# A change to a kernel

A Trainium2 kernel in raw Bass. Each change is traced through the code before it is run; then its result is given, and at the end why.

## The inputs

From the reference program:

~~~python
D_MODEL = 2048
BATCH = 1
SEQ = 256
DEPTH = 1
GMLP_CHUNK = 128
GMLP_GROUPS = 4
GMLP_GROUP_DIM = 128
GMLP_WIDTH = GMLP_GROUPS * GMLP_GROUP_DIM
DN_HEADS = 8
DN_HEAD_DIM = 128
DN_WIDTH = DN_HEADS * DN_HEAD_DIM
DN_CONV = 4
DN_CHUNK = 64
XA_HEADS = 4
XA_HEAD_DIM = 128
XA_WIDTH = XA_HEADS * XA_HEAD_DIM
N_MEM = 256
MIX_WIDTH = GMLP_WIDTH + DN_WIDTH + XA_WIDTH
EPS = 1e-6
SEG_WIDTHS = (GMLP_WIDTH, GMLP_WIDTH, GMLP_WIDTH,
              DN_WIDTH, DN_WIDTH, DN_WIDTH, DN_WIDTH, DN_HEADS, DN_HEADS,
              XA_WIDTH, XA_WIDTH)
IN_WIDTH = sum(SEG_WIDTHS)
SPLIT_POINTS = tuple(sum(SEG_WIDTHS[:i + 1]) for i in range(len(SEG_WIDTHS) - 1))
CHUNK = 64
Q_BLOCK = 2 * CHUNK
HEAD_DIM = 128
SB_HEADS = 8
FOX_HEADS = 8
SB_WIDTH = SB_HEADS * HEAD_DIM
FOX_WIDTH = FOX_HEADS * HEAD_DIM
IN_SPLITS = [SB_WIDTH, SB_WIDTH, SB_WIDTH,
             FOX_WIDTH, FOX_WIDTH, FOX_WIDTH,
             FOX_HEADS,
             D_MODEL, D_MODEL]
PEER_HEADS = 8
def setup_inputs(seed=0):
    out = dict(first_inputs(seed))
    for name, value in second_inputs(seed + 1).items():
        if name != "x":
            out[name + "_2"] = value
    return out
def setup_inputs(seed=0):
    import zlib
    import numpy as np
    out = dict(_drawn_inputs(seed))
    spreads = {}
    factors = {'mem_norm_g': 4.917,
     'norm_mix_gain_2': 2.681,
     'norm_final_gain_2': 7.358,
     'norm_ffn_gain_2': 4.768}
    for name, (base, spread) in spreads.items():
        noise = np.random.default_rng([zlib.crc32(name.encode()), seed]).standard_normal(out[name].shape)
        drawn = base * np.exp(spread * noise) if base else spread * noise
        out[name] = __import__('jax').numpy.asarray(drawn.astype(out[name].dtype))
    for name, factor in factors.items():
        out[name] = (out[name] * factor).astype(out[name].dtype)
    return out
~~~

## The kernel

This version passes the check below. Parts that the changes do not touch are left out, as marked.

~~~python
import concourse.bass as bass
from concourse import mybir
from concourse.alu_op_type import AluOpType as ALU
from contextlib import ExitStack
F32 = mybir.dt.float32
F32R = mybir.dt.float32r
U32 = mybir.dt.uint32
ACT = mybir.ActivationFunctionType
AX = mybir.AxisListType.X
P = 128
D = 2048
KT = D // P
S = 256
TT = S // P
EPS = 1e-6
SCALE = float(P) ** -0.5
NEG_INF = -1e30
DN_HEADS = 8
HEADS = 8
XA_HEADS = 4
GROUPS = 4
CHUNK = 64
CHUNKS = S // CHUNK
LEVELS = 6
TAPS = 4
TOPK = 16
RING = 4
HALF = KT // 2
ONEHOTS = 16
GATE_GROUPS = (1, 1, 2) * 4
KV_UNITS, IN_UNITS, OUT_UNITS, IN2_UNITS, BR_UNITS = 8, 52, KT, 80, KT // 2 * 2
EXPERT_CHUNKS = 8
CHUNK_UNITS = 2 * KT
U_KV = 0
U_IN = U_KV + KV_UNITS
U_OUT = U_IN + IN_UNITS
U_IN2 = U_OUT + OUT_UNITS
U_BR = U_IN2 + IN2_UNITS
U_OUT2 = U_BR + BR_UNITS
U_Q = U_OUT2 + OUT_UNITS
U_EXP = U_Q + OUT_UNITS
U_END = U_EXP + EXPERT_CHUNKS * CHUNK_UNITS
AHEAD = 3
IDENT, ONES, TRI_LE, TRI_LT, TRI_GT, C64_LE, C64_GT, IOTA, LEVEL0 = range(9)
NCONST = LEVEL0 + LEVELS
G_MEM, G_LN, G_FINAL, G_MIX, G_FFN, G_OUT = range(6)
def shape_constants():
    import numpy as np
    a, b = np.arange(P)[:, None], np.arange(P)[None, :]
    same = (a // CHUNK) == (b // CHUNK)
    rows = [a == b, a >= 0 * b, a <= b, a < b, a > b, same & (a <= b), same & (a > b), 0 * a + b]
    for lev in range(LEVELS):
        s = 1 << lev
        rows.append((a // (2 * s) == b // (2 * s)) & (a // s < b // s))
    return np.ascontiguousarray(np.stack([(r + 0 * b).astype(np.float32) for r in rows], 1))
def expert_order():
    order = [("up", e) for e in range(AHEAD)] + [("down", 0)]
    for e in range(AHEAD, EXPERT_CHUNKS):
        order += [("up", e), ("down", e - AHEAD + 1)]
    return order + [("down", e) for e in range(EXPERT_CHUNKS - AHEAD + 1, EXPERT_CHUNKS)]
ORDER = expert_order()
def first_unit(kind, e):
    return U_EXP + KT * ORDER.index((kind, e))
class Chain:
    def __init__(self, eng, sem):
        self.eng, self.sem, self.n, self.steps = eng, sem, 0, 0
    def __call__(self, ins):
        ins.then_inc(self.sem, 1)
        self.n = self.n + 1
        self.steps += 1
        self.eng.wait_ge(self.sem, self.n)
    def loop(self, start, end, per, body):
        base, s0 = self.n, self.steps
        with self.eng.Fori(start, end) as i:
            self.n = i * per + (base - start * per)
            body(i)
        assert self.steps - s0 == per, (self.steps - s0, per)
        self.n = base + (end - start) * per
def program(nc, ap, out, g_dram):
    ctx = ExitStack()
    with ctx:
        base = [16512]
        def at(name, shape, off, dt=F32):
            return nc.alloc_sbuf_tensor_at(name, shape, dt, offset=off)
        def take(nbytes):
            off = base[0]
            base[0] += (nbytes + 31) // 32 * 32
            assert base[0] <= 229344, base[0]
            return off
        def sem(name):
            return ctx.enter_context(nc.semaphore(name))
        K = 1024
        raw = at("raw", [P, RING, KT, P], take(32 * K))
        X = at("X", [P, KT, S], take(16 * K))
# ... lines 95 to 112 left out
        A = lambda k: o_A + int(k * K)
        def c(n):
            return cst[:, n, :]
        ab_bias, a_log, f_bias, eps = small[:, 16:32], small[:, 32:40], small[:, 40:48], small[:, 9:10]
        ident = c(IDENT)
        ones = c(ONES)
        mixed = at("mixed", [P, KT, S], A(0))
        qkv = at("qkv", [P, 24, S], A(16))
# ... lines 121 to 134 left out
        wst = at("wst", [P, GROUPS, P], o_T + 10 * K)
        bs_row = at("bs_row", [1, GROUPS * P], o_T + 12 * K)
        kbg = at("kbg", [P, 16, P], o_hi)
        kd = at("kd", [P, 16, P], o_hi + 8 * K)
        at_ = at("at_", [P, 16, P], o_lo)
        ait = at("ait", [P, 16, P], o_lo + 8 * K)
        pt = at("pt", [P, 16, P], o_T)
        qt = at("qt", [P, 16, P], o_T + 8 * K)
        dec = at("dec", [P, 16, P], A(40))
        xt = at("xt", [P, 16, P], A(56))
        expr = at("expr", [P, 8, S], A(48))
        st = [at("st0", [P, 8, P], A(48)), at("st1", [P, 8, P], A(56))]
        vn = at("vn", [P, 8, P], A(52))
        odn = at("odn", [P, 8, S], o_lo)
        odn_sq = at("odn_sq", [P, 8, S], o_T)
        odn_rs = at("odn_rs", [P, 8, S], A(40))
        vb = at("vb", [P, 16, P], A(32))
        kcd = at("kcd", [P, 16, P], A(24))
        sm = A(64.5)
        nx = at("nx", [P, 16], sm)
        rs = at("rs", [P, 16], sm + 64)
        gbt = at("gbt", [P, TT, 2, 8], sm + 128)
        gcol = at("gcol", [P, TT, 2, 8], sm + 256)
        ecol = at("ecol", [P, TT, 2, 8], sm + 384)
        bex = at("bex", [P, TT, 8], sm + 512)
# ... lines 160 to 162 left out
        egl = at("egl", [P, 8, CHUNKS], sm + 640 + 2 * K)
# ... lines 164 to 209 left out
        banks = ctx.enter_context(nc.psum_tensor("banks", [P, 8, 512], F32))
        unit_ps = banks[:, 0:2, :]
        ps = banks[:, 2:8, :]
        psf = ps.rearrange("p b n -> p (b n)")
# ... lines 214 to 225 left out
        def sg(name):
            if name not in signals:
                signals[name] = sem(name)
            return signals[name]
        def gated(e):
            up = hid_upper if e < EXPERT_CHUNKS - 2 else (xhi, xlo)[e % 2]
            return up, hid_lower[e % 3]
        GH = HEADS // 2
        SCORES = GH * 3 * P
        at_banks = (ps_a, ps_b)
        za_g = [za[:].rearrange("p h n -> p (h n)")[:, g * SCORES:(g + 1) * SCORES] for g in range(2)]
        zb_g = [zb[:].rearrange("p h n -> p (h n)")[:, g * SCORES:(g + 1) * SCORES] for g in range(2)]
        def pq(g):
            two = banks[:, 6:8, :] if g % 2 == 0 else banks[:, 0:2, :]
            return two[:, 0, :], two[:, 1, :]
        block = ctx.enter_context(nc.Block())
        @block.sync
        def _(sp):
            for q in range(4):
                sp.dma_start(mem_in[:, 4 * q:4 * q + 4, :], ap["mem"][:, 4 * q:4 * q + 4, :]).then_inc(mem_ld[q], 16)
            sp.dma_start(cst[:], ap["consts"]).then_inc(cst_in, 16)
            sp.dma_start(gains[:], ap["gains"]).then_inc(cst_in, 16)
            sp.dma_start(cw[:], ap["conv"]).then_inc(cst_in, 16)
            sp.dma_start(wab[:], ap["w_abf"]).then_inc(cst_in, 16)
            sp.dma_start(small[:, 0:1], ap["dn_g"]).then_inc(cst_in, 16)
# ... lines 251 to 253 left out
            def load(src, u0, i, j):
                lead = i * 8 + (2 * (u0 + j) - 6)
                if not (isinstance(lead, int) and lead <= 0):
                    sp.wait_ge(lo_ready, lead)
                n = i * RING + j
                sp.dma_start(raw[:, j, :, :].rearrange("p k m -> p (k m)"),
                             src[bass.ds(n, 1)].rearrange("a p n -> p (a n)")).then_inc(raw_in[j], 16)
            def stream(src, n, u0, first=0):
                with sp.Fori(first, n // RING) as i:
                    for j in range(RING):
                        load(src, u0, i, j)
# ... lines 265 to 283 left out
        def _(pool):
            def lower(u0, u1):
                with pool.Fori(u0 // RING, u1 // RING) as i:
                    for j in range(RING):
                        for h in range(2):
                            s = (2 * j + h) % 4
                            pool.wait_ge(hi_ready, i * 8 + (2 * j + h + 1))
                            pool.tensor_tensor(wlo[:, s, :, :], raw[:, j, h * HALF:(h + 1) * HALF, :],
                                               whi[:, s, :, :].bitcast(F32), ALU.subtract).then_inc(lo_ready, 1)
            lower(0, U_OUT)
            pool.wait_ge(sg("exp_row"), 1)
            pool.wait_ge(sg("qk"), 1)
            pool.tensor_tensor(qkv[:, 0:8, :], qkv[:, 0:8, :], expr[:], ALU.mult).then_inc(sg("q_decayed"), 1)
            lower(U_OUT, U_END)
        @block.scalar
        def _(act):
            step = Chain(act, a_chain)
            def conv_unit(i, u0, d):
                j = d % RING
                act.wait_ge(raw_in[j], i * 16 + 16 * ((u0 + d) // RING + 1))
                for h in range(2):
                    lead = i * 8 + (2 * (u0 + d) + h - 3)
                    if not (isinstance(i, int) and lead <= 0):
                        act.wait_ge(pe_half, lead)
                    act.activation(whi[:, (2 * j + h) % 4, :, :], raw[:, j, h * HALF:(h + 1) * HALF, :],
                                   ACT.Copy).then_inc(hi_ready, 1)
            def segment(u0, n, body=None, first=False, after=None):
                def run(i):
                    for j in range(RING):
                        if u0 + j + 1 < U_END or not isinstance(i, int):
                            conv_unit(i, u0, j + 1)
                        if body:
                            body(i, j, u0)
                        if after and j in after:
                            after[j]()
# ... lines 319 to 325 left out
            def into(dst, func):
                def body(i, j, u0):
                    act.wait_ge(pe_half, i * 8 + (2 * (u0 + j) + 2))
                    act.activation(dst[:, bass.ds(i * RING + j, 1), :], unit_ps[:, j % 2:j % 2 + 1, 0:S], func
                                   ).then_inc(evac[j % 2], 1)
                return body
            def wait_units(u):
                act.wait_ge(evac[0], u // 2)
                act.wait_ge(evac[1], u // 2)
            def norm_squares(n, src, ready):
                for q in range(4):
                    act.wait_ge(*ready[q])
                    act.activation(T16[:, 4 * q:4 * q + 4, :], src[:, 4 * q:4 * q + 4, :], ACT.Square).then_inc(norm_sq, 1)
            def residual_segment(n, u0):
                segment(u0, 8)
                for q in range(4):
                    act.wait_ge(evac[0], (u0 + 4 * q + 4) // 2)
                    act.wait_ge(evac[1], (u0 + 4 * q + 4) // 2)
                    act.activation(T16[:, 4 * q:4 * q + 4, :], X[:, 4 * q:4 * q + 4, :], ACT.Square).then_inc(norm_sq, 1)
                    if q < 1 or (q < 2 and u0 + KT < U_END):
                        segment(u0 + 8 + 4 * q, 4)
                    elif q == 1:
                        segment(u0 + 12, 4, after={})
            def rsqrt_of(dst, sums, n):
                step(act.activation(dst, sums, ACT.Ln, scale=1.0 / n, bias=eps))
                return act.activation(dst, dst, ACT.Exp, scale=-0.5)
            def norm_root(n):
                act.wait_ge(norm_sum, n + 1)
                if n == 0:
                    act.wait_ge(sg("eps_set"), 1)
                rsqrt_of(rstd[:], psf[:, 0:S], D).then_inc(norm_std, 1)
            def upper(ready, src=T16):
                for q in range(4):
                    act.wait_ge(*ready[q])
                    act.activation(xhi[:, 4 * q:4 * q + 4, :], src[:, 4 * q:4 * q + 4, :], ACT.Copy).then_inc(lin_hi, 1)
            norm_squares(0, mem_in, [(mem_ld[q], 16) for q in range(4)])
            act.wait_ge(cst_in, 16 * 7)
            act.activation(wab_hi[:], wab[:], ACT.Copy).then_inc(sg("wab_hi"), 1)
            conv_unit(0, 0, 0)
            norm_root(0)
# ... lines 366 to 390 left out
            def centred_squares():
                act.wait_ge(sg("ln_centred"), 1)
                act.activation(vsq[:], gv[:], ACT.Square).then_inc(sg("ln_sq"), 1)
            segment(U_IN + 24, 4, into(mixed[:, 8:12, :], ACT.Silu), after={1: centred_squares})
            def exp_sums():
                act.wait_ge(sg("gcol_in"), 1)
                act.activation(ecol[:], gcol[:], ACT.Exp).then_inc(sg("ecol"), 1)
            def layer_std():
                act.wait_ge(sg("ln_sqsum"), 1)
                rsqrt_of(rstd[:], psf[:, 1536:1536 + S], GROUPS * P).then_inc(sg("ln_std"), 1)
            def head_squares(w):
                if w == 0:
                    act.wait_ge(sg("sgu"), 1)
                act.activation(qk_sq[:], qkv[:, 8 * w:8 * w + 8, :], ACT.Square).then_inc(sg("qk_sq"), 1)
            def head_norms(w):
                act.wait_ge(sg("qk_ss"), w + 1)
                if w:
                    act.wait_ge(sg("qk_scaled"), w)
                rsqrt_of(qk_rs[:].rearrange("p h n -> p (h n)"), ps_a, 1).then_inc(sg("qk_rs"), 1)
            def conv_quad(i, after={}):
                for j in range(RING):
                    conv_unit(i, U_IN + 28, j + 1)
                    if i or j:
                        n = i * RING + j - 1
                        act.wait_ge(evac[n % 2], (U_IN + 28 + n) // 2 + 1)
                        act.activation(qkv[:, bass.ds(i * RING + (j - 1), 1), :], ycv[:, (j + 1) % 2:(j + 1) % 2 + 1, :], ACT.Silu
                                       ).then_inc(conv_used, 1)
                    if j in after:
                        after[j]()
# ... lines 420 to 425 left out
            act.wait_ge(evac[1], U_OUT // 2)
            act.activation(qkv[:, 23, :], ycv[:, 1, :], ACT.Silu).then_inc(conv_used, 1)
            act.wait_ge(sg("dec_arg"), 16)
            act.activation(expr[:].rearrange("p h n -> p (h n)"), ps_a, ACT.Exp).then_inc(sg("exp_row"), 1)
            act.activation(dec[:], dec[:], ACT.Exp).then_inc(sg("dec_exp"), 1)
            act.wait_ge(sg("k_t"), 1)
            act.wait_ge(sg("kbg"), 2)
            for n in range(16):
                h, t = n // 2, n % 2
                act.activation(kd[:, n, :], ps_b[:, n * P:(n + 1) * P], ACT.Copy, scale=ecol[:, t, 1, h:h + 1]).then_inc(sg("kd"), 1)
            act.wait_ge(sg("v_dt"), 1)
            for n in range(16):
                h, t = n // 2, n % 2
                act.activation(vb[:, n, :], ps_b[:, n * P:(n + 1) * P], ACT.Copy, scale=gbt[:, t, 1, h:h + 1]).then_inc(sg("vb"), 1)
            for g in range(4):
                act.wait_ge(sg("inv_p0"), g + 1)
                act.activation(pt[:, 4 * g:4 * g + 4, :].rearrange("p a n -> p (a n)"), ps[:, g, :], ACT.Copy
                               ).then_inc(sg("inv_upd"), 1)
            with act.Fori(1, LEVELS) as lev:
                for g in range(4):
                    act.wait_ge(sg("inv_x"), lev * 4 + (g - 3))
                    act.activation(xt[:, 4 * g:4 * g + 4, :].rearrange("p a n -> p (a n)"), ps[:, g, :], ACT.Copy
                                   ).then_inc(sg("inv_xc"), 1)
            act.wait_ge(sg("kcd_mm"), 1)
            act.activation(kcd[:].rearrange("p a n -> p (a n)"), psf[:, 0:2048], ACT.Copy, scale=-1.0).then_inc(sg("kcd"), 1)
            for cch in range(CHUNKS):
                cols = slice(cch * CHUNK, (cch + 1) * CHUNK)
                act.wait_ge(sg("odn_ss"), cch + 1)
                rsqrt_of(odn_rs[:, :, cols], ps[:, 5, :].rearrange("p (h n) -> p h n", h=8), P).then_inc(sg("odn_rs"), 1)
            upper([(sg("mixed_done"), 1)] + [(sg("mixed_done"), CHUNKS)] * 3, mixed)
            residual_segment(2, U_OUT)
            norm_root(2)
            norm_squares(3, X, [(sg("x2_done"), q + 1) for q in range(4)])
            norm_root(3)
            upper([(lin_src, 8 + q + 1) for q in range(4)])
            segment(U_IN2, 16, into(sga, ACT.Sigmoid))
            segment(U_IN2 + 16, 16, into(sgb, ACT.Sigmoid))
            act.wait_ge(sg("f_in"), 1)
            step(act.activation(fl[:], fcol[:], ACT.Abs))
            step(act.activation(fl[:], fl[:], ACT.Exp, scale=-1.0))
            act.activation(fl[:], fl[:], ACT.Ln, bias=1.0).then_inc(sg("f_ln"), 1)
# ... lines 467 to 481 left out
            for g in range(2):
                act.wait_ge(sg("fx_pt_mm"), g + 1)
                act.activation(zb_g[g], at_banks[g][:, 0:SCORES], ACT.Copy).then_inc(sg("fx_pt"), 1)
            upper([(sg("sb_done"), 1), (sg("sb_done"), 2), (sg("fx_done"), 1), (sg("fx_done"), 2)])
            segment(U_BR, BR_UNITS)
# ... lines 487 to 491 left out
            def gather(g16):
                b = g16 % 2
                if g16 >= 2:
                    act.wait_ge(sg(f"gate_store{b}"), g16 // 2 * 16)
                for q in range(4):
                    act.wait_ge(sg("gate_mm"), g16 * 16 + (4 * q + 4))
                    act.activation(gst[:, b, :, 4 * q:4 * q + 4].rearrange("p e t -> p t e"),
                                   ps[:, q, :].rearrange("p (t e) -> p t e", t=4), ACT.Copy).then_inc(sg("gate_out"), 1)
                act.wait_ge(sg("gate_out"), g16 * 4 + 4)
                act.dma_start(g_dram[g16],
                              gst[:, b, :, :].rearrange("p e t -> p (e t)")).then_inc(sg(f"gate_store{b}"), 16)
            def load_gates(e):
                if e:
                    act.wait_ge(sg("gates_used"), 4 * e)
                else:
                    for b in range(2):
                        act.wait_ge(sg(f"gate_store{b}"), 8 * 16)
                act.dma_start(gch[:], g_dram[:, :, e * (KT * 16):(e + 1) * (KT * 16)].rearrange("g p n -> p g n")
                              ).then_inc(sg("gate_in"), 16)
            def exp_gates():
                act.wait_ge(sg("gate_arg"), 1)
                g3 = picks[:, :, 2, :]
                act.activation(g3, g3, ACT.Exp).then_inc(sg("gate_exp"), 1)
# ... lines 515 to 556 left out
        def _(dve):
            step = Chain(dve, v_chain)
            def norm(n, src, gain, dst, low=None, done=None):
                dve.wait_ge(norm_std, n + 1)
                for k in range(KT):
                    ins = dve.scalar_tensor_tensor(dst[:, k, :], src[:, k, :], gains[:, gain, k:k + 1], rstd[:],
                                                   ALU.mult, ALU.mult)
                    if k % 4 == 3:
                        ins.then_inc(lin_src if done is None else done, 1)
                    if done is None and k == 11:
                        lower_half(low, 0)
                if done is None:
                    lower_half(low, 1)
            def lower_half(n, half, src=T16):
                for q in (2 * half, 2 * half + 1):
                    dve.wait_ge(lin_hi, 4 * n + q + 1)
                    dve.tensor_tensor(xlo[:, 4 * q:4 * q + 4, :], src[:, 4 * q:4 * q + 4, :],
                                      xhi[:, 4 * q:4 * q + 4, :].bitcast(F32), ALU.subtract).then_inc((lin_lo, lin_lo2)[half], 1)
            def lower(n, src=T16):
                lower_half(n, 0, src)
                lower_half(n, 1, src)
            def segment(u0, n, body):
                with dve.Fori(0, n // RING) as i:
                    for j in range(RING):
                        dve.wait_ge(pe_half, i * 8 + (2 * (u0 + j) + 2))
                        body(i, j).then_inc(evac[j % 2], 1)
            def blk(t, i, j):
                return t[:, bass.ds(i * RING + j, 1), :]
            def into(dst, scale=None):
                def body(i, j):
                    src = unit_ps[:, j % 2:j % 2 + 1, 0:S]
                    if scale is None:
                        return dve.tensor_copy(blk(dst, i, j), src)
                    return dve.tensor_scalar(blk(dst, i, j), src, scale, None, ALU.mult)
                return body
            def add_to_x(i, j):
                return dve.tensor_tensor(blk(X, i, j), unit_ps[:, j % 2:j % 2 + 1, 0:S], blk(X, i, j), ALU.add)
# ... lines 594 to 612 left out
            dve.tensor_tensor(gbt[:].rearrange("p a b h -> p a (b h)"), psf[:, S:S + 32].rearrange("p (a n) -> p a n", a=TT),
                              ab_bias.unsqueeze(1).broadcast_to([P, TT, 16]), ALU.add).then_inc(sg("ab_in"), 1)
            f3 = lambda t: t[:].rearrange("p a n -> p (a n)")
            sc4 = psf[:, 1024:3072].rearrange("p (n m) -> p n m", m=S)
            dve.wait_ge(sg("xa_scores"), 1)
            dve.tensor_reduce(nx[:, 0:8], sc4, AX, ALU.max, negate=True).then_inc(sg("xa_max"), 1)
            dve.wait_ge(sg("softplus"), 1)
            g_ = gbt[:, :, 0, :]
# ... lines 621 to 639 left out
            def conv(i):
                for j in range(RING):
# ... lines 642 to 648 left out
                    for late in range(1, TAPS):
# ... lines 650 to 652 left out
                        else:
                            ins.then_inc(evac[j % 2], 1)
            def scale_heads(w):
                t = qkv[:, 8 * w:8 * w + 8, :]
                dve.wait_ge(sg("qk_rs"), w + 1)
                dve.scalar_tensor_tensor(t, qk_rs[:], (SCALE, 1.0)[w], t, ALU.mult, ALU.mult).then_inc(sg("qk_scaled"), 1)
# ... lines 659 to 663 left out
            for g in range(GROUPS):
                ins = dve.tensor_scalar(gv[:, g, :], gv[:, g, :], small[:, 1 + g:2 + g], small[:, 5 + g:6 + g], ALU.mult, ALU.add)
            ins.then_inc(sg("ln_out"), 1)
            conv(1)
            dve.wait_ge(sg("v_t"), 1)
# ... lines 669 to 685 left out
                    dve.tensor_scalar(dec[:, 2 * h + t, :], ps_a[:, h * S + t * P:h * S + (t + 1) * P],
                                      gcol[:, t, 0, h:h + 1], 0.0, ALU.subtract, ALU.min).then_inc(sg("dec_arg"), 1)
            dve.wait_ge(sg("k_t"), 1)
            for t in range(TT):
                dve.tensor_tensor(v4(kbg)[:, :, t, :], pk[:, :, t, :], bex[:, t, :].unsqueeze(2).broadcast_to([P, 8, P]), ALU.mult).then_inc(sg("kbg"), 1)
            dve.wait_ge(sg("dec_exp"), 1)
            step(dve.tensor_tensor(dec[:], dec[:], c(C64_LE).unsqueeze(1).broadcast_to([P, 16, P]), ALU.mult))
            dve.wait_ge(sg("kk"), 1)
            dve.tensor_tensor(f3(at_), ps_a, f3(dec), ALU.mult).then_inc(sg("kk_out"), 1)
            dve.wait_ge(sg("qk"), 1)
            dve.tensor_tensor(f3(ait), ps_a, f3(dec), ALU.mult).then_inc(sg("qk_out"), 1)
            dve.wait_ge(sg("exp_row"), 1)
            step(dve.tensor_copy(egl[:], expr[:].rearrange("p h (c n) -> p h c n", n=CHUNK)[:, :, :, CHUNK - 1]))
            dve.wait_ge(sg("beta_bc"), 1)
            dve.wait_ge(sg("kk_out"), 1)
            four = lambda t, g: t[:, 4 * g:4 * g + 4, :]
            flat4 = lambda t, g: four(t, g).rearrange("p a n -> p (a n)")
            for g in range(4):
                step(dve.tensor_tensor(flat4(at_, g), ps_b[:, g * 512:(g + 1) * 512], flat4(at_, g), ALU.mult))
                step(dve.tensor_tensor(four(dec, g), four(at_, g), c(LEVEL0).unsqueeze(1).broadcast_to([P, 4, P]), ALU.mult))
                dve.tensor_tensor(four(qt, g), ident.unsqueeze(1).broadcast_to([P, 4, P]), four(dec, g), ALU.subtract).then_inc(sg("inv_q0"), 1)
            dve.wait_ge(sg("inv_q0"), 4)
            for g in range(4):
                dve.tensor_tensor(four(dec, g), four(at_, g), c(LEVEL0 + 1).unsqueeze(1).broadcast_to([P, 4, P]), ALU.mult).then_inc(sg("inv_a"), 1)
            def level(lev, last=False):
                if not last:
                    for g in range(4):
                        m = cst[:, bass.ds(lev + (LEVEL0 + 1), 1), :].broadcast_to([P, 4, P])
                        dve.wait_ge(sg("inv_x"), lev * 4 + (g - 3))
                        dve.tensor_tensor(four(dec, g), four(at_, g), m, ALU.mult).then_inc(sg("inv_a"), 1)
                for g in range(4):
                    dve.wait_ge(sg("inv_pq"), lev * 4 + (g - 3))
                    step(dve.tensor_tensor(flat4(pt, g), flat4(pt, g), pq(g)[0], ALU.subtract))
                    dve.tensor_tensor(flat4(qt, g), flat4(qt, g), pq(g)[1], ALU.subtract).then_inc(sg("inv_upd"), 1)
            step.loop(1, LEVELS - 1, 4, level)
            level(LEVELS - 1, last=True)
            def finish(cch):
                cols = slice(cch * CHUNK, (cch + 1) * CHUNK)
                o, gate = odn[:, :, cols], mixed[:, 4:12, cols]
                dve.wait_ge(sg("odn_rs"), cch + 1)
                step(dve.scalar_tensor_tensor(o, o, small[:, 0:1], odn_rs[:, :, cols], ALU.mult, ALU.mult))
                dve.tensor_tensor(gate, gate, o, ALU.mult).then_inc(sg("mixed_done"), 1)
            for cch in range(CHUNKS):
                po = CHUNK * (cch % 2)
                pr = slice(po, po + CHUNK)
                dve.wait_ge(sg("vnew_mm"), cch + 1)
                dve.tensor_copy(vn[pr].rearrange("p h n -> p (h n)"), psf[pr, 0:1024]).then_inc(sg("vnew"), 1)
                if cch < CHUNKS - 1:
                    dve.wait_ge(sg("ds_mm"), cch + 1)
                    if cch == 0:
                        dve.tensor_copy(st[1][:].rearrange("p h n -> p (h n)"), psf[:, 1536:2560]).then_inc(sg("state"), 1)
                    else:
                        for h in range(8):
                            ins = dve.scalar_tensor_tensor(st[(cch + 1) % 2][:, h, :], st[cch % 2][:, h, :], egl[:, h, cch:cch + 1],
                                                           psf[:, 1536 + h * P:1536 + (h + 1) * P], ALU.mult, ALU.add)
                        ins.then_inc(sg("state"), 1)
                if cch:
                    finish(cch - 1)
                dve.wait_ge(sg("o_mm"), cch + 1)
                o_, sq = (t[:, :, cch * CHUNK:(cch + 1) * CHUNK] for t in (odn, odn_sq))
                dve.tensor_copy(o_, ps[:, 2, :].rearrange("p (h n) -> p h n", h=8)).then_inc(sg("o_out"), 1)
                dve.wait_ge(sg("o_out"), cch + 1)
                dve.tensor_tensor(sq, o_, o_, ALU.mult).then_inc(sg("odn_sq"), 1)
            finish(CHUNKS - 1)
            dve.wait_ge(sg("mixed_done"), CHUNKS)
            lower(2, mixed)
            segment(U_OUT, OUT_UNITS, add_to_x)
            norm(2, X, G_FINAL, X, done=sg("x2_done"))
            dve.wait_ge(sg("x2_done"), 4)
            norm(3, X, G_MIX, T16, 3)
            dve.wait_ge(lin_lo2, 8)
            dve.wait_ge(sg("f_mm"), 1)
            dve.tensor_copy(f8[:], psf[0:8, 0:S]).then_inc(sg("f_row"), 1)
            dve.wait_ge(sg("f_t"), 1)
            dve.tensor_tensor(fcol[:], psf[:, S:S + 16].rearrange("p (a n) -> p a n", a=TT),
                              f_bias.unsqueeze(1).broadcast_to([P, TT, 8]), ALU.add).then_inc(sg("f_in"), 1)
            dve.wait_ge(sg("f_ln"), 1)
            dve.scalar_tensor_tensor(fcol[:], fcol[:], 0.0, fl[:], ALU.min, ALU.subtract).then_inc(sg("f_col"), 1)
# ... lines 764 to 787 left out
            def keep_values(g, moved, kept):
                dve.wait_ge(moved, g + 1)
                dve.tensor_copy(values(g), at_banks[g][:, 0:GH * S]).then_inc(kept, 1)
# ... lines 791 to 801 left out
            for g in range(2):
# ... lines 803 to 808 left out
                step(dve.tensor_reduce(nfx[:, n:n + GH], l0(fa), AX, ALU.max, negate=True))
                dve.tensor_reduce(nfx[:, n + GH:n + 2 * GH], l1(fa), AX, ALU.max, negate=True).then_inc(sg("fx_max"), 1)
            for g in range(2):
                n = 2 * GH * g
# ... lines 813 to 824 left out
            with dve.Fori(0, BR_UNITS // 2) as i:
# ... lines 826 to 831 left out
                dve.wait_ge(evac[1], i + (U_BR // 2 + 1))
                dve.tensor_tensor(ga, ga, gb, ALU.add).then_inc(sg("merged"), 1)
            lower(5, sga)
            segment(U_OUT2, OUT_UNITS, add_to_x)
# ... lines 836 to 838 left out
            def top16(vals, idx, src):
                work = rest[:, 0:src.shape[-1]]
                step(dve.max(vals[:, 0:8], src))
                step(dve.max_index(idx[:, 0:8], vals[:, 0:8], src))
                step(dve.match_replace(work, vals[:, 0:8], src, -3.0e38))
                step(dve.max(vals[:, 8:16], work))
                step(dve.max_index(idx[:, 8:16], vals[:, 8:16], work))
            scf = sc[:].rearrange("p t a n -> p (t a n)")
            for n in range(8):
                dve.wait_ge(sg("key_scores"), n + 1)
                dve.tensor_copy(scf[:, n * 512:(n + 1) * 512], ps[:, n % 6, :]).then_inc(sg("key_out"), 1)
            dve.wait_ge(sg("key_out"), 8)
            heads = lambda t: t.rearrange("p (h k) -> p h k", h=8)
# ... lines 852 to 891 left out
            def onehots(g16):
                for b8 in range(0, ONEHOTS, 8):
                    if not isinstance(g16, int):
                        dve.wait_ge(sg("gate_mm"), g16 * ONEHOTS + (b8 + 8 - ONEHOTS))
                    row = sel[:, 1:2, bass.ds(g16 * ONEHOTS + b8, 8)].rearrange("p a n -> p (a n)")
                    dve.tensor_tensor(oh2[:, b8:b8 + 8, :], c(IOTA).unsqueeze(1).broadcast_to([P, 8, P]),
                                      row.unsqueeze(2).broadcast_to([P, 8, P]), ALU.is_equal).then_inc(sg("oh2"), 1)
                    for b in range(b8, b8 + 8):
                        col = lambda a: sel[:, a, bass.ds(g16 * ONEHOTS + b, 1)]
                        dve.tensor_scalar(oh1[:, b, :], c(IOTA), col(0), col(2), ALU.is_equal, ALU.mult).then_inc(sg("oh"), 1)
# ... lines 902 to 937 left out
        def _(pe):
            def mm(o, lhsT, rhs, start=True, stop=True, **k):
                return nc.tensor.matmul(o, lhsT, rhs, start=start, stop=stop, **k)
# ... lines 941 to 963 left out
            def segment(u0, n, paired=False, hi=xhi, lo=xlo, ready=None):
                first = int(ready is not None)
                for j in range(2 * first):
                    unit_body(u0, j, hi, lo, u0 // 2, paired, ready)
                with pe.Fori(first, n // 2) as i:
                    for j in range(2):
                        unit_body(i * 2 + u0, j, hi, lo, i + u0 // 2, paired)
            def norm_sums(n, quarters=range(4)):
                for q in quarters:
                    pe.wait_ge(norm_sq, 4 * n + q + 1)
                    for k in range(4 * q, 4 * q + 4):
                        z = mm(psf[:, 0:S], ones, T16[:, k, :], k == 0, k == KT - 1)
                if q == 3:
                    z.then_inc(norm_sum, 1)
            def residual_segment(n, u0, hi=xhi, lo=xlo, ready=None):
                segment(u0, 12, False, hi, lo, ready)
                norm_sums(n, (0, 1))
                segment(u0 + 12, 4, False, hi, lo)
                norm_sums(n, (2, 3))
            def tr(o, i, idn=None):
                return nc.tensor.transpose(o, i, ident if idn is None else idn)
# ... lines 985 to 994 left out
            def narrow(col, n, done):
                for k in range(KT):
                    mm(psf[0:n, 0:S], wab_hi[:, k, col:col + n], xhi[:, k, :], k == 0, False)
                    mm(psf[0:n, 0:S], wab_hi[:, k, col:col + n], xlo[:, k, :], False, False)
                    z = mm(psf[0:n, 0:S], wab_lo[:, k, col:col + n], xhi[:, k, :], False, k == KT - 1)
                z.then_inc(done, 1)
            def by_token(rows, n, done):
                for t in range(TT):
                    z = tr(psf[:, S + t * n:S + (t + 1) * n], rows[:, t * P:(t + 1) * P], ident[0:n, 0:n])
                z.then_inc(done, 1)
# ... lines 1005 to 1068 left out
            def head_sums(w):
                pe.wait_ge(sg("qk_sq"), w + 1)
                for h in range(8):
                    z = mm(ps_a[:, h * S:(h + 1) * S], ones, qk_sq[:, h, :])
                z.then_inc(sg("qk_ss"), 1)
# ... lines 1074 to 1079 left out
            segment(U_IN + 48, 4)
            def rows(dst, src, done):
                for h in range(8):
                    z = mm(dst[:, h * S:(h + 1) * S], ident[0:8, h:h + 1].to_broadcast([8, P]), src[:, :])
                z.then_inc(done, 1)
# ... lines 1085 to 1097 left out
            z.then_inc(sg("kk"), 1)
            pe.wait_ge(sg("kd"), 16)
            pe.wait_ge(sg("kbg"), 2)
            pe.wait_ge(conv_used, 24)
# ... lines 1102 to 1108 left out
            z.then_inc(sg("qk"), 1)
            pe.wait_ge(sg("vb"), 16)
            rows(ps_b, bt8, sg("beta_bc"))
            for g in range(4):
# ... lines 1113 to 1126 left out
                    pe.wait_ge(sg("inv_xc"), lev * 4 + (g - 3))
                    if g >= 2:
                        pe.wait_ge(sg("inv_upd"), lev * 4 + (g - 1))
                    for n in range(4 * g, 4 * g + 4):
                        mm(pq(g)[0][:, (n % 4) * P:(n % 4 + 1) * P], qt[:, n, :], xt[:, n, :])
                    for n in range(4 * g, 4 * g + 4):
                        z = mm(pq(g)[1][:, (n % 4) * P:(n % 4 + 1) * P], xt[:, n, :], qt[:, n, :])
                    z.then_inc(sg("inv_pq"), 1)
            pe.wait_ge(sg("inv_upd"), LEVELS * 4)
            for n in range(16):
                z = mm(psf[:, n * P:(n + 1) * P], kbg[:, n, :], qt[:, n, :])
            z.then_inc(sg("kcd_mm"), 1)
            pe.wait_ge(sg("kcd"), 1)
            def out_sums(cch):
                pe.wait_ge(sg("odn_sq"), cch + 1)
                if cch:
                    pe.wait_ge(sg("odn_rs"), cch)
                mm(ps[:, 5, :], ones, odn_sq[:, :, cch * CHUNK:(cch + 1) * CHUNK]).then_inc(sg("odn_ss"), 1)
            pe.wait_ge(sg("q_decayed"), 1)
            for cch in range(CHUNKS):
                t, po = cch // 2, CHUNK * (cch % 2)
                pr = slice(po, po + CHUNK)
                if cch:
                    pe.wait_ge(sg("state"), cch)
                for h in range(8):
                    o = psf[pr, h * P:(h + 1) * P]
                    z = mm(o, qt[pr, 2 * h + t, pr], vb[pr, 2 * h + t, :], True, cch == 0)
                    if cch:
                        z = mm(o, kcd[:, 2 * h + t, pr], st[cch % 2][:, h, :], False, True)
                z.then_inc(sg("vnew_mm"), 1)
                o = lambda h: ps[:, 2, h * CHUNK:(h + 1) * CHUNK]
                if cch:
                    out_sums(cch - 1)
                    pe.wait_ge(sg("o_out"), cch)
                pe.wait_ge(sg("vnew"), cch + 1)
                if cch < CHUNKS - 1:
                    for h in range(8):
                        z = mm(psf[:, 1536 + h * P:1536 + (h + 1) * P], kd[pr, 2 * h + t, :], vn[pr, h, :])
                    z.then_inc(sg("ds_mm"), 1)
                for h in range(8):
                    if cch:
                        mm(o(h), st[cch % 2][:, h, :], qkv[:, h, cch * CHUNK:(cch + 1) * CHUNK], True, False)
                    z = mm(o(h), vn[pr, h, :], ait[pr, 2 * h + t, pr], cch == 0, True)
                z.then_inc(sg("o_mm"), 1)
            out_sums(CHUNKS - 1)
            residual_segment(2, U_OUT, ready=2)
            norm_sums(3)
            segment(U_IN2, 16, ready=3)
            narrow(16, 8, sg("f_mm"))
            segment(U_IN2 + 16, 16)
            pe.wait_ge(sg("f_row"), 1)
            by_token(f8, 8, sg("f_t"))
            segment(U_IN2 + 32, 16)
            pe.wait_ge(sg("f_col"), 1)
            mm(psf[0:8, 1024:1024 + P], fcol[:, 0, :], c(TRI_LE))
            mm(psf[0:8, 1024 + P:1024 + S], fcol[:, 0, :], ones, True, False)
            mm(psf[0:8, 1024 + P:1024 + S], fcol[:, 1, :], c(TRI_LE), False, True).then_inc(sg("cumf_mm"), 1)
            segment(U_IN2 + 48, 32)
            def wait_units(u):
                pe.wait_ge(evac[0], u // 2)
                pe.wait_ge(evac[1], u // 2)
            wait_units(U_BR)
            pe.wait_ge(sg("cumf"), 1)
            def values_by_token(v, g, done):
                for n in range(2 * GH):
                    z = tr(at_banks[g][:, n * P:(n + 1) * P], v[:, GH * g + n // 2, (n % 2) * P:(n % 2 + 1) * P])
                z.then_inc(done, 1)
            def weighted_values(g, done):
                w = zb_g[g]
                for h in range(GH):
                    o = at_banks[g][:, (GH + h) * S:(GH + h + 1) * S]
                    mm(o, vtk[:, GH * g + h, 0, :], w[:, h * S:(h + 1) * S], True, False)
                    z = mm(o[:, P:S], vtk[:, GH * g + h, 1, :], w[:, GH * S + h * P:GH * S + (h + 1) * P], False, True)
                z.then_inc(done, 1)
# ... lines 1201 to 1218 left out
            def logits(g):
                pe.wait_ge(sg("sb_vt"), g + 1)
                for h in range(GH):
                    pick = ident[0:8, GH * g + h:GH * g + h + 1]
                    b = at_banks[g]
                    for t, o, n in ((0, b[:, h * P:(h + 1) * P], P), (1, b[:, GH * P + h * S:GH * P + (h + 1) * S], S)):
                        sl = slice(t * P, (t + 1) * P)
                        mm(o, qb[:, GH * g + h, sl], kb[:, GH * g + h, 0:n], True, False)
                        mm(o, cf8[:, sl], pick.to_broadcast([8, n]), False, False)
                        z = mm(o, pick.to_broadcast([8, P]), ft8[:, 0:n], False, True)
                z.then_inc(sg("fx_logits"), 1)
# ... lines 1230 to 1262 left out
            def transpose_picks():
                pe.wait_ge(sg("picked"), TT)
                for t in range(TT):
                    for a in range(3):
                        z = tr(psf[:, 2048 + (4 * t + a) * P:2048 + (4 * t + a + 1) * P], picks[:, t, a, :])
                z.then_inc(sg("picks_t"), 1)
            def gates(g16):
                for q in range(4):
                    if g16:
                        pe.wait_ge(sg("gate_out"), g16 * 4 + (q - 3))
                    if q % 2 == 0:
                        pe.wait_ge(sg("oh2"), g16 * 2 + (q // 2 + 1))
                    for b in range(4 * q, 4 * q + 4):
                        pe.wait_ge(sg("oh"), g16 * 16 + (b + 1))
                        mm(ps[:, q, (b % 4) * P:(b % 4 + 1) * P], oh2[:, b, :], oh1[:, b, :]).then_inc(sg("gate_mm"), 1)
            for kind, e in ORDER:
                u0 = first_unit(kind, e)
# ... lines 1280 to 1296 left out
def kernel(**inputs):
# ... lines 1298 to 1300 left out
    def units(w):
        k, n = w.shape
        return w.reshape(k // P, P, n // P, P).transpose(2, 1, 0, 3).reshape(n // P, P, k)
    def features(x):
        return x.T.reshape(KT, P, S).transpose(1, 0, 2)
    def column(v):
        return v.reshape(-1, P).T
# ... lines 1308 to 1314 left out
    qa, ka, va, qb, kb, vb, fl, ga, gb = (w2[:, cuts2[i]:cuts2[i + 1]] for i in range(9))
# ... lines 1316 to 1345 left out
    ap = {k: nc.dram_tensor(f"in_{k}", v.shape, mybir.dt.from_np(v.dtype), kind="ExternalInput").ap() for k, v in arrays.items()}
    out = nc.dram_tensor("out", (P, KT, S), F32, kind="ExternalOutput").ap()
    g_dram = nc.dram_tensor("gates", (16, P, P * 16), F32, kind="Internal").ap()
# ... lines 1349 to 1353 left out
~~~

## The check

Each version is built for the chip and then run in the instruction-level simulator with its race detector on. The run must end, and the outputs must be finite and agree with the reference within bounds. A version can fail by a data race, a semaphore race, a deadlock, NaN or inf, wrong values, a read of memory that it has not written, or a refusal by the build. The simulator fills memory that was never written with NaN and refuses most reads of bytes that still belong to an earlier tile. The race detector takes semaphore waits and drains, with what follows from them, as order. Queue order serves between TensorE's matmuls and transposes, except in the row-tile case below; on another engine it does not order a compute instruction's write after an earlier compute instruction's read, whatever the distance. It also counts as data races, when nothing orders them, two engines on one PSUM bank and 32-partition quadrant, reads included; two matmuls from different row tiles of one tiling mode into one bank and quadrant; and two Pool instructions in which different Q7 cores both read or both write the same 16 partitions, the cores being counted from each operand's start partition. A wait on an engine's compute instruction covers its earlier compute instructions. Most reads of SBUF or PSUM bytes last written under another tensor's name are refused, padding included.

## Change 1, to the kernel above

~~~diff
--- before.py
+++ after.py
@@ -144,7 +144,7 @@
         xt = at("xt", [P, 16, P], A(56))
         expr = at("expr", [P, 8, S], A(48))
         st = [at("st0", [P, 8, P], A(48)), at("st1", [P, 8, P], A(56))]
-        vn = at("vn", [P, 8, P], A(52))
+        vn = [at("vn0", [P, 8, P], A(52)), at("vn1", [P, 8, P], A(60))]
         odn = at("odn", [P, 8, S], o_lo)
         odn_sq = at("odn_sq", [P, 8, S], o_T)
         odn_rs = at("odn_rs", [P, 8, S], A(40))
@@ -235,6 +235,8 @@
         at_banks = (ps_a, ps_b)
         za_g = [za[:].rearrange("p h n -> p (h n)")[:, g * SCORES:(g + 1) * SCORES] for g in range(2)]
         zb_g = [zb[:].rearrange("p h n -> p (h n)")[:, g * SCORES:(g + 1) * SCORES] for g in range(2)]
+        val = (banks[:, 6:8, :].rearrange("p b n -> p (b n)"), banks[:, 0:2, :].rearrange("p b n -> p (b n)"))
+        scan_o, scan_ds, scan_ss = banks[:, 2, :], banks[:, 3:5, :].rearrange("p b n -> p (b n)"), banks[:, 5, :]
         def pq(g):
             two = banks[:, 6:8, :] if g % 2 == 0 else banks[:, 0:2, :]
             return two[:, 0, :], two[:, 1, :]
@@ -448,10 +450,23 @@
                                    ).then_inc(sg("inv_xc"), 1)
             act.wait_ge(sg("kcd_mm"), 1)
             act.activation(kcd[:].rearrange("p a n -> p (a n)"), psf[:, 0:2048], ACT.Copy, scale=-1.0).then_inc(sg("kcd"), 1)
-            for cch in range(CHUNKS):
+            def odn_norm(cch):
                 cols = slice(cch * CHUNK, (cch + 1) * CHUNK)
                 act.wait_ge(sg("odn_ss"), cch + 1)
-                rsqrt_of(odn_rs[:, :, cols], ps[:, 5, :].rearrange("p (h n) -> p h n", h=8), P).then_inc(sg("odn_rs"), 1)
+                rsqrt_of(odn_rs[:, :, cols], scan_ss.rearrange("p (h n) -> p h n", h=8), P).then_inc(sg("odn_rs"), 1)
+            for cch in range(CHUNKS):
+                pr = slice(CHUNK * (cch % 2), CHUNK * (cch % 2) + CHUNK)
+                act.wait_ge(sg("vnew_mm"), cch + 1)
+                if cch == 0:
+                    act.wait_ge(sg("vn_zero"), 2)
+                act.activation(vn[cch % 2][pr, 4:8, :].rearrange("p h n -> p (h n)"), val[cch // 2][pr, 512:1024], ACT.Copy
+                               ).then_inc(sg("vnew_late"), 1)
+                if cch:
+                    odn_norm(cch - 1)
+                act.wait_ge(sg("o_mm"), cch + 1)
+                act.activation(odn_sq[:, :, cch * CHUNK:(cch + 1) * CHUNK], scan_o.rearrange("p (h n) -> p h n", h=8), ACT.Square
+                               ).then_inc(sg("odn_sq"), 1)
+            odn_norm(CHUNKS - 1)
             upper([(sg("mixed_done"), 1)] + [(sg("mixed_done"), CHUNKS)] * 3, mixed)
             residual_segment(2, U_OUT)
             norm_root(2)
@@ -695,7 +710,7 @@
             dve.wait_ge(sg("qk"), 1)
             dve.tensor_tensor(f3(ait), ps_a, f3(dec), ALU.mult).then_inc(sg("qk_out"), 1)
             dve.wait_ge(sg("exp_row"), 1)
-            step(dve.tensor_copy(egl[:], expr[:].rearrange("p h (c n) -> p h c n", n=CHUNK)[:, :, :, CHUNK - 1]))
+            dve.tensor_copy(egl[:], expr[:].rearrange("p h (c n) -> p h c n", n=CHUNK)[:, :, :, CHUNK - 1]).then_inc(sg("egl"), 1)
             dve.wait_ge(sg("beta_bc"), 1)
             dve.wait_ge(sg("kk_out"), 1)
             four = lambda t, g: t[:, 4 * g:4 * g + 4, :]
@@ -725,27 +740,29 @@
                 dve.wait_ge(sg("odn_rs"), cch + 1)
                 step(dve.scalar_tensor_tensor(o, o, small[:, 0:1], odn_rs[:, :, cols], ALU.mult, ALU.mult))
                 dve.tensor_tensor(gate, gate, o, ALU.mult).then_inc(sg("mixed_done"), 1)
+            dve.wait_ge(sg("egl"), 1)
+            dve.wait_ge(sg("q_decayed"), 1)
+            dve.memset(vn[0][CHUNK:P], 0.0).then_inc(sg("vn_zero"), 1)
+            dve.memset(vn[1][0:CHUNK], 0.0).then_inc(sg("vn_zero"), 1)
             for cch in range(CHUNKS):
-                po = CHUNK * (cch % 2)
-                pr = slice(po, po + CHUNK)
+                pr = slice(CHUNK * (cch % 2), CHUNK * (cch % 2) + CHUNK)
                 dve.wait_ge(sg("vnew_mm"), cch + 1)
-                dve.tensor_copy(vn[pr].rearrange("p h n -> p (h n)"), psf[pr, 0:1024]).then_inc(sg("vnew"), 1)
-                if cch < CHUNKS - 1:
-                    dve.wait_ge(sg("ds_mm"), cch + 1)
+                dve.tensor_copy(vn[cch % 2][pr, 0:4, :].rearrange("p h n -> p (h n)"), val[cch // 2][pr, 0:512]).then_inc(sg("vnew"), 1)
+                for h4 in range(0, 8, 4) if cch < CHUNKS - 1 else ():
+                    dve.wait_ge(sg("ds_mm"), 2 * cch + h4 // 4 + 1)
                     if cch == 0:
-                        dve.tensor_copy(st[1][:].rearrange("p h n -> p (h n)"), psf[:, 1536:2560]).then_inc(sg("state"), 1)
-                    else:
-                        for h in range(8):
-                            ins = dve.scalar_tensor_tensor(st[(cch + 1) % 2][:, h, :], st[cch % 2][:, h, :], egl[:, h, cch:cch + 1],
-                                                           psf[:, 1536 + h * P:1536 + (h + 1) * P], ALU.mult, ALU.add)
-                        ins.then_inc(sg("state"), 1)
+                        dve.tensor_copy(st[1][:, h4:h4 + 4, :].rearrange("p h n -> p (h n)"), scan_ds[:, h4 * P:(h4 + 4) * P]
+                                        ).then_inc(sg("state"), 1)
+                        continue
+                    for h in range(h4, h4 + 4):
+                        ins = dve.scalar_tensor_tensor(st[(cch + 1) % 2][:, h, :], st[cch % 2][:, h, :], egl[:, h, cch:cch + 1],
+                                                       scan_ds[:, h * P:(h + 1) * P], ALU.mult, ALU.add)
+                    ins.then_inc(sg("state"), 1)
+                dve.wait_ge(sg("o_mm"), cch + 1)
+                dve.tensor_copy(odn[:, :, cch * CHUNK:(cch + 1) * CHUNK], scan_o.rearrange("p (h n) -> p h n", h=8)).then_inc(sg("o_out"), 1)
+                dve.wait_ge(sg("o_out"), cch + 1)
                 if cch:
                     finish(cch - 1)
-                dve.wait_ge(sg("o_mm"), cch + 1)
-                o_, sq = (t[:, :, cch * CHUNK:(cch + 1) * CHUNK] for t in (odn, odn_sq))
-                dve.tensor_copy(o_, ps[:, 2, :].rearrange("p (h n) -> p h n", h=8)).then_inc(sg("o_out"), 1)
-                dve.wait_ge(sg("o_out"), cch + 1)
-                dve.tensor_tensor(sq, o_, o_, ALU.mult).then_inc(sg("odn_sq"), 1)
             finish(CHUNKS - 1)
             dve.wait_ge(sg("mixed_done"), CHUNKS)
             lower(2, mixed)
@@ -1136,37 +1153,52 @@
             for n in range(16):
                 z = mm(psf[:, n * P:(n + 1) * P], kbg[:, n, :], qt[:, n, :])
             z.then_inc(sg("kcd_mm"), 1)
+            def clear(bank, rows=slice(0, P)):
+                mm(bank[rows], ones[CHUNK:CHUNK + 1, rows], vn[0][CHUNK:CHUNK + 1, 0:4, :].rearrange("p h n -> p (h n)"), True, False)
+            halves = (slice(0, CHUNK), slice(CHUNK, P))
+            last = lambda h: h % 4 == 3
+            pe.wait_ge(sg("vn_zero"), 2)
+            for t in range(TT):
+                for b in range(2):
+                    for rows_ in halves:
+                        clear(val[t][:, b * 512:(b + 1) * 512], rows_)
+            for t, rows_ in ((1, halves[1]), (1, halves[0]), (0, halves[1]), (0, halves[0])):
+                first_chunk = t == 0 and rows_ == halves[0]
+                for h in range(8):
+                    z = mm(val[t][rows_, h * P:(h + 1) * P], qt[:, 2 * h + t, rows_], vb[:, 2 * h + t, :], False, first_chunk and last(h))
+            z.then_inc(sg("vnew_mm"), 1)
             pe.wait_ge(sg("kcd"), 1)
             def out_sums(cch):
                 pe.wait_ge(sg("odn_sq"), cch + 1)
                 if cch:
                     pe.wait_ge(sg("odn_rs"), cch)
-                mm(ps[:, 5, :], ones, odn_sq[:, :, cch * CHUNK:(cch + 1) * CHUNK]).then_inc(sg("odn_ss"), 1)
+                mm(scan_ss, ones, odn_sq[:, :, cch * CHUNK:(cch + 1) * CHUNK]).then_inc(sg("odn_ss"), 1)
             pe.wait_ge(sg("q_decayed"), 1)
+            o = lambda h: scan_o[:, h * CHUNK:(h + 1) * CHUNK]
             for cch in range(CHUNKS):
                 t, po = cch // 2, CHUNK * (cch % 2)
                 pr = slice(po, po + CHUNK)
                 if cch:
-                    pe.wait_ge(sg("state"), cch)
-                for h in range(8):
-                    o = psf[pr, h * P:(h + 1) * P]
-                    z = mm(o, qt[pr, 2 * h + t, pr], vb[pr, 2 * h + t, :], True, cch == 0)
-                    if cch:
-                        z = mm(o, kcd[:, 2 * h + t, pr], st[cch % 2][:, h, :], False, True)
-                z.then_inc(sg("vnew_mm"), 1)
-                o = lambda h: ps[:, 2, h * CHUNK:(h + 1) * CHUNK]
-                if cch:
+                    for h in range(8):
+                        if h % 4 == 0:
+                            pe.wait_ge(sg("state"), 2 * (cch - 1) + h // 4 + 1)
+                        z = mm(val[t][pr, h * P:(h + 1) * P], kcd[:, 2 * h + t, pr], st[cch % 2][:, h, :], False, last(h))
+                    z.then_inc(sg("vnew_mm"), 1)
+                    pe.wait_ge(sg("o_out"), cch)
+                    pe.wait_ge(sg("odn_sq"), cch)
+                    clear(scan_o)
+                    for h in range(8):
+                        mm(o(h), st[cch % 2][:, h, :], qkv[:, h, cch * CHUNK:(cch + 1) * CHUNK], False, False)
                     out_sums(cch - 1)
-                    pe.wait_ge(sg("o_out"), cch)
                 pe.wait_ge(sg("vnew"), cch + 1)
+                pe.wait_ge(sg("vnew_late"), cch + 1)
                 if cch < CHUNKS - 1:
                     for h in range(8):
-                        z = mm(psf[:, 1536 + h * P:1536 + (h + 1) * P], kd[pr, 2 * h + t, :], vn[pr, h, :])
-                    z.then_inc(sg("ds_mm"), 1)
+                        z = mm(scan_ds[:, h * P:(h + 1) * P], kd[:, 2 * h + t, :], vn[cch % 2][:, h, :])
+                        if h % 4 == 3:
+                            z.then_inc(sg("ds_mm"), 1)
                 for h in range(8):
-                    if cch:
-                        mm(o(h), st[cch % 2][:, h, :], qkv[:, h, cch * CHUNK:(cch + 1) * CHUNK], True, False)
-                    z = mm(o(h), vn[pr, h, :], ait[pr, 2 * h + t, pr], cch == 0, True)
+                    z = mm(o(h), vn[cch % 2][:, h, :], ait[:, 2 * h + t, pr], cch == 0, cch == 0 or h == 7)
                 z.then_inc(sg("o_mm"), 1)
             out_sums(CHUNKS - 1)
             residual_segment(2, U_OUT, ready=2)
~~~

### Trace

1. The hunks, in order.
- `vn` becomes `vn0` at A(52) and `vn1` at A(60), 4 KiB each.
- New PSUM views: `val[0]` banks 6-7, `val[1]` banks 0-1, `scan_o` bank 2, `scan_ds` banks 3-4, `scan_ss` bank 5.
- ScalarE: copies heads 4-7 of `val` to `vn` (`vnew_late`), squares `scan_o` into `odn_sq`, `odn_norm` reads `scan_ss`.
- VectorE: the `egl` copy leaves the chain and signals `egl`.
- VectorE: two memsets (`vn_zero`), heads 0-3 to `vn`, state update in two halves, copy of `scan_o` to `odn`; its square is removed.
- TensorE: `clear`, all `qt`·`vb` products up front, full-partition contractions, `ds_mm` twice per chunk.

2. SBUF aliasing. `vn0` covers A(52)-A(56), the upper half of `expr` (A(48)-A(56)). The printed readers of `expr` are the `egl` copy and the Pool multiply. The memsets follow `dve.wait_ge(sg("egl"), 1)` and `dve.wait_ge(sg("q_decayed"), 1)`, which close both. `vn1` covers A(60)-A(64), the upper half of `xt` (A(56)-A(64)); `st1` ends at A(60) and `sm` starts at A(64.5). TensorE last reads `xt` in level 5, and VectorE has waited `inv_pq` 5·4+0 = 20 before the memsets. No allocation grows.

3. The dropped `step` on `egl`. Its wait also covered the `ait` read of `dec`. The next write of `dec` comes after `step(dve.tensor_tensor(flat4(at_, g), ...))`, whose wait covers earlier VectorE instructions, so that write stays ordered. `Chain.n` counts calls, so the loop base moves by itself. The reads of `egl` come after the new `egl` wait.

4. `clear` on `val`. Banks 6-7 and 0-1 are `pq(g)`, last read by VectorE in `level(LEVELS - 1)`. `pe.wait_ge(sg("inv_upd"), LEVELS * 4)` = 24 (4 from ScalarE, 20 from VectorE) precedes the clears. ScalarE's `kcd` read of `psf[:, 0:2048]` is banks 2-5, disjoint from them. Operands: `ones[64:65, rows]` and `vn[0][64:65, 0:4, :]` both start at partition 64, K = 1, 512 fp32 columns fill one bank, and the output starts at partition 0 or 64. Those `vn0` bytes are zeros written under that name, and `pe.wait_ge(sg("vn_zero"), 2)` orders them. All clears share one row tile, and the products that follow use all 128 rows, another tiling mode.

5. Accumulation bits. The Trainium skill, "PSUM — Partial Sum Buffer", states that a first matmul clears the bits of its bank on the quadrants it writes. Each clear on `val` covers its own two quadrants, writes zeros over 512 columns and sets the bits there. The `qt`·`vb` and `kcd`·`st` matmuls, `start=False`, add onto that. For `scan_o` at cch = 0 each head is a single start-and-stop matmul; at cch ≥ 1 `clear(scan_o)` opens the bank and both sets of eight add. The sums match the old ones.

6. Full-partition contraction. `qt[:, 2h+t, rows_]` now contracts over 128 rows. The level masks reach blocks of 2·32 = 64, and `at_` and `ait` carry `C64_LE`, so `qt` and `ait` are zero across chunks. `kd` is unmasked, but `vn[cch % 2]` is zero in the other half: `vn0` rows 64-127, `vn1` rows 0-63, never overwritten since `pr` picks rows 0-63 for even and 64-127 for odd chunks. Every byte of `vn` that TensorE reads is written first: memset, VectorE heads 0-3, ScalarE heads 4-7.

7. Evacuating `val`. At cch = 0 VectorE reads `val[0][0:64, 0:512]`, bank 6, and ScalarE reads `val[0][0:64, 512:1024]`, bank 7, both after `vnew_mm` 1, which sits on the last product. At cch = 1 TensorE writes rows 64-127 of banks 6-7 after `vnew` 1 and `vnew_late` 1. At cch = 2 and 3 the pair is bank 0 and bank 1. The two readers never share a bank here. `vn0` is rewritten at cch = 2 after `vnew_mm` 3, whose matmul follows the cch = 0 readers on TensorE, so the wait covers them.

8. `scan_ds` and `state`. `ds_mm` counts 1, 2 at cch = 0, then 3, 4, then 5, 6; VectorE waits 2·cch+1 and 2·cch+2. Heads 0-3 are columns 0-511, bank 3; heads 4-7 are bank 4, so VectorE reads bank 3 while TensorE writes bank 4. TensorE waits `state` 1, 2 at cch = 1 and 5, 6 at cch = 3, before it next writes banks 3-4. The first writes to banks 2-4 follow `pe.wait_ge(sg("kcd"), 1)`. These counts agree.

9. `scan_o`, bank 2: are its two readers ordered? ScalarE: `act.wait_ge(sg("o_mm"), cch + 1)`, then the Square of `scan_o` over all 128 partitions. VectorE: `dve.wait_ge(sg("o_mm"), cch + 1)`, then `dve.tensor_copy(odn[...], scan_o...)` over the same partitions.
- Before its Square at cch = 0 ScalarE has waited `vnew_mm` 1, `vn_zero` 2 and `o_mm` 1. `o_mm` 1 follows `vnew` 1, an earlier VectorE instruction than the copy; ScalarE never waits `o_out`.
- Before its copy at cch = 0 VectorE has waited `vnew_mm` 1, `ds_mm` 1 and 2, and `o_mm` 1. These follow `vnew_late` 1, earlier than the Square; VectorE never waits `odn_sq`.
- At cch = 1 VectorE's latest view of ScalarE is `vnew_late` 2, again earlier than that chunk's Square. Trips 2 and 3 repeat this.
`pe.wait_ge(sg("o_out"), cch)` and `pe.wait_ge(sg("odn_sq"), cch)` order only the next TensorE write after both reads. The PSUM page cited above reports a collision for a ScalarE read against a VectorE read on one bank and quadrant, and the check counts it, reads included. The pair is unordered in all four quadrants on every trip.

10. `odn_sq` and `scan_ss`. `odn_sq` overlays `pt` (8 KiB at `o_T`); the Square follows `o_mm`, which follows `inv_upd` 24 and the inversion matmuls. `out_sums(cch)` waits `odn_sq` cch+1 and `odn_rs` cch before writing bank 5, which only ScalarE reads in the scan. `finish` follows `dve.wait_ge(sg("o_out"), cch + 1)`, covering its read of `odn`.

11. Progress at cch = 1. TensorE needs `state` 2, `o_out` 1 and `odn_sq` 1, all produced from `ds_mm` 2 and `o_mm` 1. ScalarE signals `vnew_late` 2 before `odn_norm(0)`, which needs `odn_ss` 1, issued before TensorE waits `vnew` 2. `finish(0)` needs `odn_rs` 1, then available. At the end `o_mm` 4, `odn_sq` 4, `odn_ss` 4, `odn_rs` 4 and `mixed_done` 4 arrive in turn, with no cycle.

12. `unit_body` and the definitions of `ps_a` and `ps_b` are left out; nothing above rests on them.

13. Weighing. Aliasing, operands, values and counts close on printed lines, and no printed operand breaks a stated build rule. One fault remains, step 9: the ScalarE Square and the VectorE copy of bank 2, both released by `o_mm` 1 with no wait between them. It is independent of schedule and is met at cch = 0. The forecast is a data race, a PSUM bank conflict on `scan_o`.

Verdict before the run: it fails with a data race (chance of passing: 4 in 100).

### Result

The version failed with a data race.

~~~text
PsumBankConflict: PSUM bank conflict (core 0): Activation READ(banks) and the earlier DVE READ(banks) both use PSUM bank 2, partitions 0-31, and nothing orders them: the earlier instruction is DVE instruction #277 and engine Activation is only synchronized with DVE instructions through #274.
Prior Instruction I-4145 : DVE TensorCopy wait:S[o_mm]>=1 out=[dt.float32@odn_94_set:[[2048, 128], [256, 8], [1, 64]]] in=[dt.float32@banks_set+1024:[[4096, 128], [1, 512]]]  update:S[o_out]++1
Current Instruction I-1284 : ACT Activation wait:S[o_mm]>=1 out=[dt.float32@odn_sq_95_set:[[2048, 128], [256, 8], [1, 64]]] in=[dt.float32@banks_set+1024:[[4096, 128], [1, 512]], 0, 1, 0] func=ActivationFunctionType.Square  update:S[odn_sq]++1
~~~

## Trying a fix

Step 9 found this fault. The Square (I-1284) and the VectorE copy (I-4145, DVE #277) both wait only `o_mm` 1, while Activation knows DVE through #274. ScalarE must wait for the copy's own signal, `o_out` cch+1, which itself follows `o_mm` cch+1.

~~~diff
--- before.py
+++ after.py
@@ -464,5 +464,5 @@
                 if cch:
                     odn_norm(cch - 1)
-                act.wait_ge(sg("o_mm"), cch + 1)
+                act.wait_ge(sg("o_out"), cch + 1)
                 act.activation(odn_sq[:, :, cch * CHUNK:(cch + 1) * CHUNK], scan_o.rearrange("p (h n) -> p h n", h=8), ACT.Square
                                ).then_inc(sg("odn_sq"), 1)
~~~

Each Square now follows that chunk's copy, so bank 2 has one reader at a time on all four trips. `o_out` counts one per chunk, and the copy precedes `finish(cch - 1)`, so it needs nothing from this Square; no cycle forms. TensorE still waits `o_out` and `odn_sq` before `clear(scan_o)`. The remaining risk is a later fault that the stop at the first chunk hid, such as in the accumulation over cleared banks; passing is likely. Chance of passing: 89 in 100.

The patched version passed the check.

The run confirms that waiting `o_out` orders the Square after the copy. It does not test other hunks alone, and the patched version was not run on a chip. The patch cures the fault and keeps the change whole. The overlap of the two bank 2 reads is gone, and the Square now also follows the VectorE state updates that stand ahead of the copy. The "must" before the diff is too strict: a VectorE wait for `odn_sq` cch+1 before the copy would also order the pair, but that form was not run. `pe.wait_ge(sg("o_out"), cch)` is now implied by `odn_sq`; no other place needs mending.

## Why change 1 failed

The deciding rule is the check's own: two engines on one PSUM bank and quadrant need an order, reads included. The Trainium skill, "PSUM — Partial Sum Buffer", agrees. Before the change only VectorE read this output, and it squared `o_` from SBUF.

A chip would be harmed whenever the two reads overlap: that page reports status 1004 and wrong read data for a ScalarE read against a VectorE read (not run for this kernel).

The trace in hindsight. Step 9 decided it and named the reported pair, bank and trip.

One clause of step 9 is false: "These follow `vnew_late` 1" includes `vnew_mm` 1, which precedes it, since ScalarE waits `vnew_mm` 1 before that copy. Only `ds_mm` 1, 2 and `o_mm` 1 follow it; the finding stands.

Step 8 leaves out `state` 3, 4 at cch = 2, which guard that chunk's writes to banks 3-4 and are in the code. Of the writes to banks 3-4, its `state` 5, 6 at cch = 3 guard only those after the scan, since the `ds_mm` products stop at cch = 2.

Step 12's "nothing above rests on them" holds for the names listed, but step 6's claim that `qt` is zero across chunks rests partly on the left-out inversion matmuls that feed `xt`. The patched version keeps those lines and passed, so the simulator found no fault in them; the pass does not prove each reason that the trace gave.

To carry over. When a change hands part of a PSUM evacuation to a second engine, list every engine that reads or writes each bank and quadrant. Any two of them need an order, and two readers that wait on the same matmul signal are not ordered with each other by it.
